# A change to a kernel

A Trainium2 kernel in raw Bass. Each change is traced through the code before it is run; then its result is given, and at the end why.

## The inputs

From the reference program:

~~~python
D_MODEL = 1024
BATCH = 1
SEQ = 256
DEPTH = 2
CHUNK = 64
Q_BLOCK = 128
N_MIXERS = 3
N_HEADS = 16
HEAD_DIM = D_MODEL // N_HEADS
INNER = N_HEADS * HEAD_DIM
IDX_HEADS = 8
IDX_DIM = 64
TOPK_MAX = 256
DIFF_HEADS = N_HEADS // 2
DIFF_DIM = HEAD_DIM
ROPE_THETA = 10000.0
LN_EPS = 1e-5
RMS_EPS = 1e-5
ALPHA = (2.0 * DEPTH) ** 0.25
BETA = (8.0 * DEPTH) ** -0.25
A_IN = 4 * INNER + IDX_HEADS * IDX_DIM + IDX_HEADS + IDX_DIM
B_IN = 4 * INNER
C_IN = 4 * INNER
N_MEM = 256
GRID_W = 64
EPS = 1e-6
FOURIER_GROUPS = 4
FOURIER_GROUP_DIM = D_MODEL // 8
FOURIER_WIDTH = FOURIER_GROUPS * FOURIER_GROUP_DIM
NA_HEADS = 4
NA_HEAD_DIM = D_MODEL // 8
NA_WIDTH = NA_HEADS * NA_HEAD_DIM
NA_KH = 8
NA_KW = 16
AB_IN_WIDTH = FOURIER_WIDTH + 3 * NA_WIDTH
AB_OUT_WIDTH = FOURIER_WIDTH + NA_WIDTH
CONV_WIDTH = 3
XA_HEADS = 4
XA_HEAD_DIM = D_MODEL // XA_HEADS
D_FF = 2 * D_MODEL
N_EVEN = (DEPTH + 1) // 2
N_ODD = DEPTH // 2
_drawn_inputs = setup_inputs
def setup_inputs(seed=0):
    out = dict(first_inputs(seed))
    for name, value in second_inputs(seed + 1).items():
        if name != "x":
            out[name + "_2"] = value
    return out
def setup_inputs(seed=0):
    import zlib
    import numpy as np
    out = dict(_drawn_inputs(seed))
    spreads = {}
    factors = {'rpb_2': 8.0, 'xa_norm_g_2': 3.354, 'ffn_conv_b_2': 3.534}
    for name, (base, spread) in spreads.items():
        noise = np.random.default_rng([zlib.crc32(name.encode()), seed]).standard_normal(out[name].shape)
        drawn = base * np.exp(spread * noise) if base else spread * noise
        out[name] = __import__('jax').numpy.asarray(drawn.astype(out[name].dtype))
    for name, factor in factors.items():
        out[name] = (out[name] * factor).astype(out[name].dtype)
    return out
~~~

## The kernel

This version passes the check below. Parts that the changes do not touch are left out, as marked.

~~~python
import math
from contextlib import ExitStack
import numpy as np
import concourse.bass as bass
from concourse import mybir
F32 = mybir.dt.float32
F32R = mybir.dt.float32r
ALU = mybir.AluOpType
ACT = mybir.ActivationFunctionType
P = 128
D = 1024
S = 256
KT = D // P
CW = 256
# ... lines 15 to 26 left out
XA_SCALE = float(CW) ** -0.5
# ... lines 28 to 45 left out
def schedule():
    phases, at, count = {}, 0, {"act": 0, "dve": 0}
    order = []
    def add(name, chunks, reader, outs=None, deep=1, wide=False, apart=False):
# ... lines 50 to 53 left out
        p.base = count[reader]
        p.end = p.base + p.outs
# ... lines 56 to 58 left out
        p.before = order[-2] if len(order) >= 2 else None
        p.pair = 0 if p.prev is None else p.prev.pair if p.prev.apart else 2 - p.prev.pair
# ... lines 61 to 81 left out
    add("kn", 2, "dve", apart=True)
    add("vn", 2, "act", wide=True)
    add("fourier", 0, "dve", 4)
    add("attN", 0, "dve", 4)
    add("oab", 4, "dve")
# ... lines 87 to 104 left out
PH, NCHUNK = schedule()
# ... lines 106 to 118 left out
TOKBASE = bases(("qi", 1), ("qa", 2), ("ka", 2), ("va", 2), ("vb0", 1), ("vb1", 1), ("zf", 1), ("vn", 1), ("vx0", 2), ("vx1", 2), ("fd1", 2))
XBASE = bases(*[(u, 4) for u in ("first", "B", "mix0", "xa0", "ffn0", "mix1", "xa1", "ffn1")])
GBASE = bases(("A", 8), ("B", 8), ("ffn0", 8), ("conv", 4), ("ffn1", 8))
YBASE = bases(("A", 8), ("B", 8), ("F", 4), ("N", 4), ("X0", 4), ("ffn0", 8), ("conv", 4), ("X1", 4), ("ffn1", 8))
UBASE = bases(("A", 16), ("N", 4), ("X0", 4), ("X1", 4))
OBASE = bases(("A", 16), ("B", 16), ("F", 4), ("N", 4), ("X0", 4), ("X1", 4))
CBASE = bases(("ffn0", 8), ("conv", 4), ("ffn1", 8))
GEBASE = bases(("ffn0", 8), ("ffn1", 8))
LBASE = bases(("gb", 4), ("qn", 2), ("kn", 2), ("qx0", 4), ("fu0", 8), ("cb", 4), ("cc", 4), ("qx1", 4), ("fu1", 8))
# ... lines 128 to 131 left out
def build(nc, w, xt, memt, vecs, cst, wkw, dft, rpb, gain, out):
    ctx = ExitStack()
    with ctx:
# ... lines 135 to 143 left out
        yy = sb("yy", [P, 2, 2 * KT, S], F32R)
        xh, xl = [xx[:, q, :, :] for q in range(2)]
        yh, yl = [yy[:, q, :, :] for q in range(2)]
# ... lines 147 to 170 left out
        banks = ctx.enter_context(nc.psum_tensor("banks", [P, 8, 512], F32))
        bank = [banks[:, i, :] for i in range(8)]
        k_scratch = nc.dram_tensor("k_scratch", [2, P, KT * S], F32, kind="Internal").ap()
        m_scratch = nc.dram_tensor("m_scratch", [2, P, KT * S], F32, kind="Internal").ap()
        def wk(i):
            return work[:, 512 * i:512 * i + 512]
        def wk3(i):
            return wk(i).rearrange("p (a b) -> p a b", a=2)
# ... lines 179 to 183 left out
        def b3(i):
            return bank[i][:, :].rearrange("p (a b) -> p a b", a=2)
# ... lines 186 to 198 left out
        EVEN, ODD = slice(0, P + 1), slice(P + 1, S)
        dft_s = gflat[:, 0:2 * S].rearrange("p (t n) -> p t n", t=2)
        dft_c = gflat[:, 2 * S:2 * S + 2 * P]
        def f_sums(a):
            return wk(10 + a % 2)[:, 0:S]
        def f_out(a):
            return wk(10 + a % 2)[:, S:2 * S]
# ... lines 206 to 209 left out
        FULL = (slice(0, S), slice(S, 2 * S))
        NEAR = (slice(0, P), slice(P, P + S))
        score, selneg = wk(8), wk(9)
        def rows(name):
            return NEAR if name == "A" else FULL
        def depth(name):
            return (3, 4, 5) if name == "A" else (2, 2, 3)
# ... lines 217 to 222 stand in the diff
        third = [qz[:, 12 + 2 * i:14 + 2 * i, :].rearrange("p a b -> p (a b)") for i in range(2)]
        fourth = [qz[:, 8 + 2 * i:10 + 2 * i, :].rearrange("p a b -> p (a b)") for i in range(2)]
        def turned(name, a):
            if name == "A":
                return (wk(4), wk(5), fourth[0], fourth[1])[a % 4]
            return wk(4 + a % 2)
        def turned_kept(name):
            return 4 if name == "A" else 2
        def z_kept(a):
            return (wk(2), wk(3), wk(6), wk(7), third[0])[a % 5]
        def z_args(a):
            return (wk(8), wk(9), third[1], fourth[0])[a % 4]
        def logit_bank(name, a):
            if name == "A":
                if a in (2, 3):
                    return bank[PH["attA"].pair + a % 2]
                if a >= 6:
# ... lines 240 to 245 stand in the diff
        cpad = [work[:, 516 * i:516 * i + 516].rearrange("p (a b) -> p a b", a=2) for i in range(2)]
        raw_full = [sem(f"raw_full{i}") for i in range(RAW_SLOTS)]
        first_half = sem("first_half")
        x_in = [sem(f"x_in{i}") for i in range(2)]
        const_in, kiw_in = sem("const_in"), sem("kiw_in")
        mem_in, m_saved, m_back = sem("mem_in"), sem("m_saved"), sem("m_back")
        k_saved, k_back = sem("k_saved"), sem("k_back")
# ... lines 253 to 255 left out
        act_evac, dve_evac = sem("act_evac"), sem("dve_evac")
        evac = {"act": act_evac, "dve": dve_evac}
# ... lines 258 to 266 left out
        t_full, t_evac, o_full = sem("t_full"), sem("t_evac"), sem("o_full")
        y_hi, g_lo, gated_b = sem("y_hi"), sem("g_lo"), sem("gated_b")
# ... lines 269 to 272 left out
        f_full, f_copied, f_mixed, f_joined = sem("f_full"), sem("f_copied"), sem("f_mixed"), sem("f_joined")
# ... lines 274 to 293 left out
        def _(sp):
# ... lines 295 to 318 left out
            for t in range(2):
                for b, done in enumerate((fin_act, fin_dve)):
                    sp.wait_ge(done, t + 1)
                    cols = slice(2 * CW * b, 2 * CW * b + 2 * CW)
# ... lines 323 to 327 left out
        def _(pe):
            def enter(p):
                if p.prev is not None and p.prev.apart:
                    pe.wait_ge(evac[p.prev.reader], p.prev.end - 1)
                elif p.before is not None:
                    pe.wait_ge(evac[p.before.reader], p.before.end)
            def first_tiles(name, operand, ready, tiles, halves=(0, 1)):
                p = PH[name]
                oh, ol = [operand[:, q, :, :] for q in range(2)]
                slot, b = p.n0 % 2, b3(p.pair)
                for k in tiles:
                    for j in halves:
                        if k == 0:
                            pe.wait_ge(lo_ready, 2 * p.n0 + j + 1)
                        if j == 0:
                            for which in ready(k):
                                pe.wait_ge(*which)
                        for q in range(3):
                            mm = pe.matmul(b[:, j, :], (wh, wl, wh)[q][:, slot, j, k * P:k * P + P], (oh, oh, ol)[q][:, k, :],
                                           start=k == 0 and q == 0 and j == 0, stop=k == KT - 1 and q == 2,
                                           skip_group_check=True)
                        if k == KT - 1:
                            mm.then_inc(w_used, 1)
            def project(name, operand, ready=None, hooks={}, tile0=0, done=0):
                p = PH[name]
                oh, ol = [operand[:, q, :, :] for q in range(2)]
                if not done:
                    enter(p)
                per = 2 * p.deep
                def round_(i, first, hooks=hooks, ready=ready, last=False):
                    for c in range(per):
# ... lines 359 to 362 left out
                        b = b3(p.pair + o)
                        if p.apart:
                            b = banks[:, p.pair ^ 2 * o:, :]
                            if first and o and eighths == 0:
                                pe.wait_ge(evac[p.prev.reader], p.prev.end)
                        k0 = eighths * KT
                        early = ready if o == 0 else None
                        if eighths == 0 and not first:
                            pe.wait_ge(evac[p.reader], 2 * i + (p.base + o - 1))
                        def product(k, q, j):
                            kk, part = tile0 + k0 + k, slice(j * P, j * P + P)
# ... lines 374 to 376 left out
                            if p.apart:
                                at = slice(S, 2 * S) if q == 2 and apart else slice(0, S)
# ... lines 379 to 390 left out
                        def steps(j, tiles):
                            if early:
                                for k in tiles:
# ... lines 394 to 397 left out
                            for k in tiles:
# ... lines 399 to 409 left out
                        if early:
                            for tiles in ((range(done, KT),) if done else (range(KT - 2), range(KT - 2, KT))):
                                for j in range(2):
                                    if tiles[0] == 0:
                                        split_wait(j)
                                    steps(j, tiles)
# ... lines 416 to 427 left out
                elif hooks or p.base < 2:
# ... lines 429 to 436 left out
                elif done:
# ... lines 438 to 442 left out
            def project_tokens(name, oh, ol, ready=None, hooks={}, tile0=0, order=(0, 1, 2)):
                p = PH[name]
                enter(p)
                for c in range(p.n):
                    n = p.n0 + c
                    slot = n % 2
                    for half in range(2):
# ... lines 450 to 456 left out
                        def product(t, e, q, last):
                            k = 4 * (c % 2) + 2 * half + e
                            mm = pe.matmul(bank[p.pair + t][:, :], (oh, oh, ol)[q][:, tile0 + k, t * P:t * P + P],
                                           (wh, wl, wh)[q][:, slot, half, e * 2 * CW:(e + 1) * 2 * CW],
# ... lines 461 to 466 left out
                        def free(t):
                            if c >= 2 and c % 2 == 0 and half == 0:
                                pe.wait_ge(evac[p.reader], p.base + c - 1 + t)
# ... lines 470 to 486 left out
            def turn_stream(t):
                if t:
                    pe.wait_ge(h_kept, t)
                else:
                    pe.wait_ge(t_evac, UBASE["X1"] + 4)
                    pe.wait_ge(dve_evac, PH["ox1"].end)
# ... lines 493 to 496 left out
            def project_last(ready):
                p = PH["fd1"]
                enter(p)
                for c in range(p.n):
                    n, block, at = p.n0 + c, c // 4, c % 4
                    slot = n % 2
                    if c == 4:
                        pe.wait_ge(evac[p.prev.reader], p.prev.end)
                    for half in range(2):
                        pe.wait_ge(lo_ready, 2 * n + half + 1)
                        for t in range(2):
                            for e in range(2):
# ... lines 509 to 512 left out
                                for q in range(3):
                                    mm = pe.matmul(bank[(p.pair ^ 2 * block) + t][:, :],
                                                   (yh, yh, yl)[q][:, k, t * P:t * P + P],
                                                   (wh, wl, wh)[q][:, slot, half, e * 2 * CW:(e + 1) * 2 * CW],
# ... lines 517 to 536 left out
            def y_ready(key, low, base, tiles):
                return lambda k: ((y_hi, YBASE[key] + k // tiles + 1), (low, base + k // tiles + 1))
            def mixer_ready(k):
                return ((y_hi, YBASE["F"] + k + 1),
                        (dve_evac, (PH["fourier"].base + k if k < 4 else PH["attN"].base + k - 4) + 1))
            def scores(name, a):
                u = UBASE[name] + a
                if a >= 2:
                    pe.wait_ge(s_read, 2 * (u - 1))
                if name[0] == "X":
                    pe.wait_ge(dve_evac, PH["qx" + name[1]].base + a + 1)
                for t in range(2):
                    part = slice(t * P, t * P + P)
                    if name == "N":
                        ops = [(qz[:, a, part], kt[:, a, :])]
                    else:
                        ops = [(qz[:, 2 * a + j, part], kt[:, 2 * a + j, :]) for j in range(2)]
                    for j, (l, r) in enumerate(ops):
                        mm = pe.matmul(bank[4 + a % 2][:, rows(name)[t]], l, r, start=(j == 0), stop=(j == len(ops) - 1))
                mm.then_inc(s_full, 1)
            def score_pair(*heads):
                u = UBASE["A"] + heads[-1]
                if heads[0] == 8:
                    pe.wait_ge(act_evac, PH["va"].end)
# ... lines 561 to 564 left out
                for t in range(2):
                    for a in heads:
                        r = slice(HD * (a % 2), HD * (a % 2) + HD)
# ... lines 568 to 581 left out
                        key = rows(name)[t].start + P * s
                        mm = pe.transpose(bank[6 + a % 2][:, at:at + P], pr[:, key:key + P], ident)
                mm.then_inc(t_full, 1)
            def soft_attention(name, heads, value_ops, group, p, values_in):
                u0 = UBASE[name]
                def turn(a):
                    turn_probs(name, a)
                def values(a):
# ... lines 590 to 598 stand in the diff
                def value_pair(a):
                    pe.wait_ge(t_evac, u0 + a + 2)
                    g = a // 2
                    if g >= 2:
                        pe.wait_ge(dve_evac, p.base + g - 1)
                    b = bank[p.pair + g % 2]
                    for late in range(2):
                        for head in (a, a + 1):
                            r, cols, pr = slice(HD * (head % 2), HD * (head % 2) + HD), slice(HD * head, HD * head + HD), turned(name, head)
                            if late:
                                pe.matmul(b[r, P:S], v[:, 1, cols], pr[:, S:S + P], start=False, stop=True).then_inc(o_full, 1)
# ... lines 610 to 612 left out
                if name == "A":
                    for t in range(EARLY, heads + sums):
                        if t >= OA_FROM and t % 2 and (t - OA_FROM) // 2 < OA_TILES:
                            if t == OA_FROM:
                                pe.wait_ge(act_evac, PH["va"].end)
                            first_tiles("oa", yy, y_ready("A", g_lo, GBASE["A"], 1), [(t - OA_FROM) // 2])
                        if t < heads + turns:
                            turn(t - turns)
                        if t == EARLY + 1:
                            pe.wait_ge(act_evac, PH[values_in].end)
                            pe.wait_ge(s_read, 2 * (u0 + 3) + 2)
                            enter(p)
                        if t % 2 and t + 1 < heads:
                            score_pair(t + 1, t + 2)
                        if t % 2 == 0:
                            value_pair(t - sums - 1)
                    return
# ... lines 630 to 635 stand in the diff
                        enter(p)
                        pe.wait_ge(act_evac, PH[values_in].end)
                    if t >= sums:
                        values(t - sums)
            def norm_hooks(name):
                return {(1, 0, 1): lambda: stats(name), (1, 1, 0): lambda: bcast(name)}
            def layer_norm_hooks(l):
                return {(0, 1, 2): lambda: sums("mean" + l), (2, 0, 7): lambda: stats("var" + l), (2, 1, 5): lambda: bcast("var" + l)}
# ... lines 644 to 653 left out
            def turn_unit(u):
# ... lines 655 to 658 left out
                for m in range(4):
                    at = S * (m % 2) + P * t
                    mm = pe.transpose(bank[6 + m // 2][:, at:at + P], wk(2 + u % 2)[:, m * P:m * P + P], ident)
                mm.then_inc(rope_turned, 1)
            def turn_keys():
                pe.wait_ge(rope_done, 3)
                for t in range(2):
                    mm = pe.transpose(bank[5][:, t * P:t * P + P], wk(2)[:, t * P:t * P + P], ident)
                mm.then_inc(rope_turned, 1)
            def indexer_heads(a):
# ... lines 669 to 673 left out
                for t in range(2):
                    for head in (a, a + 1):
                        r = slice(HD * (head % 2), HD * (head % 2) + HD)
# ... lines 677 to 697 left out
            project("ga", xx, hooks={(1, 0, 2): then((turn_unit, 8)), (1, 1, 3): then((turn_unit, 9)),
# ... lines 699 to 703 left out
            def second_scores():
                pe.wait_ge(act_evac, PH["ga"].end)
# ... lines 706 to 710 left out
            project("oa", yy, y_ready("A", g_lo, GBASE["A"], 1), done=OA_TILES)
            pe.wait_ge(m_lo, 4)
            project("kx0", yy, tile0=KT, hooks=layer_norm_hooks("0"))
            project("gb", xx, x_ready("B"))
            tri = c_("tri")
            LATE = slice(P, S)
            def z_scores(*heads):
                if heads[0] % 4 == 0:
                    pe.wait_ge(act_evac, PH["qkb"].base + heads[0] // 2 + 2)
                if heads[0] >= 2:
                    pe.wait_ge(z_neg, heads[-1] - 1)
                for late in range(2):
                    for a in heads:
                        b, r = logit_bank("B", a), slice(HD * (a % 2), HD * (a % 2) + HD)
# ... lines 725 to 730 left out
            def z_sums(a):
# ... lines 732 to 739 left out
                b, sp_ = bank[6 + a % 2], wk(4 + a % 2)
# ... lines 741 to 751 left out
            def z_values(a):
                if a in (0, 8):
                    pe.wait_ge(act_evac, PH["vb1" if a else "vb0"].end)
                pe.wait_ge(z_prob, a + 2)
                g = a // 2
                if g >= 2:
                    pe.wait_ge(dve_evac, pb.base + g - 1)
                b = bank[pb.pair + g % 2]
                for part in range(3):
                    for head in (a, a + 1):
                        r, cols, pr = slice(HD * (head % 2), HD * (head % 2) + HD), slice(HD * head, HD * head + HD), z_args(head)
# ... lines 763 to 766 left out
                        else:
                            pe.matmul(b[r, P:S], v[:, 1, cols], pr[:, S:S + P], start=False, stop=True).then_inc(o_full, 1)
# ... lines 769 to 780 left out
            project("qkb", xx, hooks=hooks)
# ... lines 782 to 792 left out
                    z_sums(t - 2)
                if t == B_LOOP:
                    z_values(8)
                if t % 2 == 0:
                    z_values(t - 6)
            project("ob", yy, y_ready("B", g_lo, GBASE["B"], 1))
            project("kx1", yy, tile0=KT, hooks=layer_norm_hooks("1"))
            project_tokens("zf", xh, xl, x_ready("mix0"), {(0, 1, 1): lambda: stats("mix0"), (1, 1, 0): lambda: bcast("mix0")})
# ... lines 801 to 813 stand in the diff
                for t in range(2):
                    mm = pe.matmul(bank[6 + g % 2][:, 0:S], u_tok[:, t, g * P:g * P + P], dft_s[:, t, :],
                                   start=(t == 0), stop=(t == 1))
                mm.then_inc(f_full, 1)
            def f_channels(g):
                pe.wait_ge(f_copied, g + 1)
                if g >= 2:
                    pe.wait_ge(f_mixed, g - 1)
# ... lines 822 to 836 stand in the diff
                    project("cc", xx)
                    project("cu", xx)
                    pe.wait_ge(m_back, 32)
                project_tokens("vx" + l, yh, yl, tile0=KT)
                if l == "1":
                    project("oc", yy, y_ready("conv", g_lo, GBASE["conv"], 2))
                def first_scores(a, l=l):
                    if a == 0:
                        pe.wait_ge(k_back, 16 * int(l) + 16)
                        pe.wait_ge(rb_ready, RBS["xa" + l] + 1)
                    scores("X" + l, a)
                project("qx" + l, xx, x_ready("xa" + l),
                        hooks={**norm_hooks("xa" + l), (2, 1, 3): lambda: first_scores(0),
# ... lines 850 to 856 stand in the diff
                if l == "0":
                    project("fg0", xx)
                    project("fd0", yy, y_ready("ffn0", g_lo, GBASE["ffn0"], 2))
                else:
                    project("fg1", xx, hooks={(0, 1, 2): lambda: turn_stream(0), (1, 1, 2): lambda: turn_stream(1)})
                    project_last(y_ready("ffn1", g_lo, GBASE["ffn1"], 2))
        @block.scalar
        def _(act):
            chain = Chain(act, chain_act)
            def hi(h_):
# ... lines 867 to 875 left out
                act.activation(wh[:, n % 2, j, :], raw[:, n % RAW_SLOTS, j, :], ACT.Copy).then_inc(hi_ready, 1)
            def chunks(name, evacuate=None, split=0, last=None, hold=False, skip=0, between={}, low=None):
                p = PH[name]
                for c in range(p.n):
# ... lines 880 to 887 left out
                    if low is not None:
                        act.wait_ge(w_used, 2 * n + 2)
                        act.activation(low[:, 2 * c:2 * c + 2, :], apart(p, c)[1], ACT.Copy).then_inc(low_out, 1)
                    if p.wide and evacuate is not None:
                        if c % 2 and c // 2 >= skip:
                            for t in range(2):
# ... lines 894 to 897 left out
                                evacuate(c // 2, t, bank[p.pair + t][:, :])
                    elif c % p.deep == p.deep - 1 and evacuate is not None:
                        if p.reader == "act":
                            act.wait_ge(w_used, 2 * n + 2)
                        evacuate(c // p.deep, b3(p.pair + c // p.deep % 2))
            def rope_raw(u, t, b):
                if u >= 2:
                    act.wait_ge(rope_done, unit_done(u - 2))
                act.activation(wk(4 + u % 2), b, ACT.Copy).then_inc(act_evac, 1)
            def rope_keep(turned, dst):
                act.wait_ge(rope_turned, turned)
                for i in range(2):
                    ins = act.activation(dst[:, 2 * i:2 * i + 2, :], b3(6 + i), ACT.Copy)
# ... lines 911 to 916 left out
            def x_high(c, gain):
                if gain is None:
                    ins = act.activation(xh[:, 2 * c:2 * c + 2, :], h[:, 2 * c:2 * c + 2, :], ACT.Copy)
                else:
                    for m in (2 * c, 2 * c + 1):
                        ins = act.activation(xh[:, m, :], h[:, m, :], ACT.Copy, scale=vc(gain, m))
                ins.then_inc(x_hi, 1)
            def residual(name, stat, gain, split=0):
                p = PH[name]
                for c in range(p.n):
# ... lines 927 to 934 left out
                    if complete(p, c):
                        act.wait_ge(dve_evac, p.base + o + 1)
# ... lines 937 to 944 left out
            def spread(name, dst=rb):
                act.wait_ge(bc_full, POW[name] + 1)
                act.activation(dst[:, :], bank[5][:, 0:S], ACT.Copy).then_inc(rb_ready, 1)
            def exponentials(name, t):
                u = UBASE[name] + t
                held = 5 if name == "A" else 3
                if t >= held:
                    act.wait_ge(t_full, u - held + 1)
                for q in range(2):
                    act.wait_ge(s_read, 2 * u + q + 1)
                    act.activation(probs(name, t)[:, rows(name)[q]], wk(t % 2)[:, rows(name)[q]], ACT.Exp,
                                   bias=nmax[:, u, q:q + 1], scale=-1.0,
                                   accum_out=esum[:, u, q:q + 1]).then_inc(e_done, 1)
            def turned_out(name, a):
                act.wait_ge(t_full, UBASE[name] + a + 1)
                if a >= turned_kept(name):
                    act.wait_ge(o_full, OBASE[name] + a - turned_kept(name) + 1)
                n = 3 * P if name == "A" else 4 * P
                act.activation(turned(name, a)[:, 0:n], bank[6 + a % 2][:, 0:n], ACT.Copy).then_inc(t_evac, 1)
            def soft_attention(name, heads, high, lag, start=1):
                copies = depth(name)[1]
                for t in range(start, heads + lag):
                    if copies <= t < heads + copies:
                        turned_out(name, t - copies)
                    if t < heads:
                        exponentials(name, t)
                    high(t)
                hi(2 * PH["att" + name].n0 + 2)
            def relu(a):
# ... lines 974 to 976 left out
                act.activation(wk(6 + a % 2)[:, 0:P + S], bank[4 + a % 2][:, 0:P + S], ACT.Relu,
                               scale=HD ** -0.5).then_inc(rel_ready, 1)
            def keep_indexer():
                rope_keep(2, qi)
                act.wait_ge(rope_turned, 3)
                act.activation(ki, bank[5][:, 0:S], ACT.Copy).then_inc(rope_kept, 1)
# ... lines 983 to 1007 left out
            def columns(c):
                return slice(2 * CW * c, 2 * CW * c + 2 * CW)
            def v_copy(c, t, b):
                act.activation(v[:, t, columns(c)], b, ACT.Copy).then_inc(act_evac, 1)
            def k_copy(c, b):
                act.activation(kt[:, 2 * c:2 * c + 2, :], b, ACT.Copy).then_inc(act_evac, 1)
            def gate(c, b):
                act.activation(gt[:, 2 * c:2 * c + 2, :], b, ACT.Silu).then_inc(act_evac, 1)
            def ga(c, b):
                gate(c, b)
                for m in (2 * c, 2 * c + 1):
                    ins = act.activation(yh[:, KT + m, :], m_raw[:, m, :], ACT.Copy, scale=vc("mem", m))
# ... lines 1020 to 1029 left out
            chunks("va", va, hold=True, between={
                (0, 1): lambda: spread("mem", rb_m), (1, 1): lambda: exponentials("A", 0),
                (2, 0): lambda: exponentials("A", 1), (2, 1): lambda: exponentials("A", 2),
                (3, 0): lambda: exponentials("A", 3), (3, 1): lambda: (exponentials("A", 4), turned_out("A", 0))})
            soft_attention("A", NH, lambda t: None, 7, start=EARLY)
            act.wait_ge(dve_evac, PH["attA"].end)
            act.wait_ge(y_hi, YBASE["A"] + 7)
            act.activation(yh[:, 7, :], wk(11)[:, 0:S], ACT.Copy).then_inc(y_hi, 1)
            act.wait_ge(m_lo, 4)
            act.dma_start(m_scratch[0], yh[:, KT:, :].bitcast(F32).rearrange("p k s -> p (k s)")).then_inc(m_saved, 16)
            act.dma_start(m_scratch[1], yl[:, KT:, :].bitcast(F32).rearrange("p k s -> p (k s)")).then_inc(m_saved, 16)
# ... lines 1041 to 1058 left out
            def shifted(l, tiles, gain, stat):
                i = int(l)
                for m in tiles:
# ... lines 1062 to 1069 left out
            def saving(l, evacuate):
                def f(c, *where):
                    evacuate(c, *where)
                    if c == 0 and where[:-1] != (0,):
                        act.wait_ge(dve_evac, PH["kx" + l].end)
                        act.dma_start(k_scratch[int(l)], kt[:, :, :].rearrange("p k s -> p (k s)")).then_inc(k_saved, 16)
                return f
            def q_scaled(c, b):
                act.activation(qz[:, 2 * c:2 * c + 2, :], b, ACT.Copy, scale=HD ** -0.5).then_inc(act_evac, 1)
            def silu(c):
                act.wait_ge(dve_evac, PH["gb"].base + c + 1)
                g = gt[:, 2 * c:2 * c + 2, :]
                act.activation(g, g, ACT.Silu).then_inc(gated_b, 1)
            def keys_out():
                act.wait_ge(dve_evac, PH["kx0"].end)
# ... lines 1085 to 1090 left out
            act.activation(tri_r[:, :], c_("tri"), ACT.Copy).then_inc(tri_ready, 1)
            act.wait_ge(filled, 1)
            act.activation(ones_r[:, :], ones[:, :], ACT.Copy).then_inc(tri_ready, 1)
# ... lines 1094 to 1096 left out
            def z_soft(t):
                z = wk(t % 2)[:, 0:ZW]
# ... lines 1099 to 1129 left out
            act.wait_ge(o_full, OBASE["B"] + NH)
# ... lines 1131 to 1134 left out
            def scaled_tokens(dst):
                def f(c, t, b):
                    act.wait_ge(st_pow, POW["mix0"] + 1)
                    act.activation(dst[:, t, columns(c)], b, ACT.Copy, scale=rt[:, t:t + 1]).then_inc(act_evac, 1)
                return f
            def memory_values(c, t, b):
                act.activation(v[:, t, columns(c)], b, ACT.Copy, scale=rt_m[:, t:t + 1]).then_inc(act_evac, 1)
            chunks("zf", saving("1", scaled_tokens(u_tok)))
            spread("mix0")
            chunks("qn", low=qz)
# ... lines 1145 to 1159 stand in the diff
                    if a >= 2:
                        act.wait_ge(f_joined, a - 1)
                    act.activation(f_sums(a), bank[pf.pair + a % 2][:, 0:S], ACT.Copy).then_inc(f_mixed, 1)
                if g >= 2:
                    a = g - 2
                    act.wait_ge(f_joined, a + 1)
                    act.activation(yh[:, a, :], f_out(a), ACT.Copy).then_inc(y_hi, 1)
            def plain_high(name, heads, tiles, first):
                p = PH["att" + name]
                def f(t):
                    if t >= 4:
# ... lines 1171 to 1177 stand in the diff
            residual("oab", "xa0", "xa0")
            def stream_turned(t):
                act.wait_ge(h_turned, t + 1)
                for b in range(2):
                    ins = act.activation(z_tok[:, t, columns(b)], bank[6 + b][:, :], ACT.Copy)
                ins.then_inc(h_kept, 1)
            def last():
                p = PH["fd1"]
                for c in range(p.n):
# ... lines 1187 to 1189 left out
                    if c % 4 == 3:
                        b = c // 4
                        for t in range(2):
                            act.wait_ge(dve_evac, p.base + 2 * b + t + 1)
                            act.activation(wk(t), z_tok[:, t, columns(b)], ACT.Square, scale=D ** -0.5,
                                           accum_out=ssq[:, t, b:b + 1]).then_inc(ssq_ready, 1)
                for t in range(2):
                    act.wait_ge(fin_pow, t + 1)
                    o = out_tok[:, t, columns(0)]
                    act.activation(o, o, ACT.Copy, scale=rt[:, t:t + 1]).then_inc(fin_act, 1)
            def products(key, name, l=None, meanwhile=None):
                p = PH[name]
                taps, tiles = ("fconv" + l, 16) if l else ("conv_c", 8)
                def centre(c):
                    cv, cp = wk3(3 + c % 2), cpad[c % 2]
                    if l:
                        act.wait_ge(dve_evac, p.base + c + 1)
# ... lines 1207 to 1210 left out
                    for j in range(2):
                        m = 2 * c + j
                        if l:
                            ins = act.activation(cv[:, j, :], cp[:, j, 1:S + 1], ACT.Identity, scale=vc(taps, tiles + m),
                                                 bias=vc("fbias" + l, m))
                        else:
                            ins = act.activation(cv[:, j, :], cp[:, j, 1:S + 1], ACT.Copy, scale=vc(taps, tiles + m))
                    ins.then_inc(centre_ready, 1)
                def gelu(c):
# ... lines 1220 to 1224 left out
                    act.activation(wk(5 + c % 2), wk(3 + c % 2), ACT.Gelu).then_inc(ge_ready, 1)
                def high(c):
                    act.wait_ge(pf_ready, CBASE[key] + c + 1)
                    act.activation(yh[:, 2 * c:2 * c + 2, :], wk3(7 + c % 2), ACT.Copy).then_inc(y_hi, 1)
# ... lines 1229 to 1250 left out
            for l in "01":
                if l == "1":
# ... lines 1253 to 1255 left out
                    for part, y_ in enumerate((yh, yl)):
# ... lines 1257 to 1261 left out
                    def first_memory_values():
                        for t in range(2):
# ... lines 1264 to 1267 left out
                            memory_values(0, t, bank[PH["vx1"].pair + t][:, :])
# ... lines 1269 to 1275 left out
                chunks("qx" + l, spreading("xa" + l), hold=True, low=qz,
                       between={(3, 1): lambda: exponentials("X" + l, 0)})
                soft_attention("X" + l, 4, plain_high("X" + l, 4, 2, 0), 4)
# ... lines 1279 to 1286 left out
        def _(dve):
# ... lines 1288 to 1300 left out
            def chunks(name, evacuate=None, between=None, split=0, middle=None, hold=False, after=None, ahead=None):
                p = PH[name]
                for c in range(p.n):
# ... lines 1304 to 1313 left out
                    if c % p.deep == p.deep - 1 and evacuate is not None:
                        dve.wait_ge(w_used, 2 * n + 2)
                        evacuate(c // p.deep, apart(p, c) if p.apart else b3(p.pair + c // p.deep % 2))
                    if between is not None:
                        between(c)
            def rotated(src, dst, cos, sin, heads, done):
                if done:
                    dve.wait_ge(rope_done, done)
                a, b = [wk(i)[:, 0:heads * HD].rearrange("p (h i) -> p h i", i=HD) for i in range(2)]
                both(dve.tensor_tensor(a, src, cos, ALU.mult), dve.tensor_tensor(b, src, sin, ALU.mult))
                for q in range(2):
                    to, frm = slice(32 * q, 32 * q + 32), slice(32 - 32 * q, 64 - 32 * q)
                    ins = dst(a[:, :, to], b[:, :, frm], to)
                ins.then_inc(rope_done, 1)
            def rotate(u):
# ... lines 1329 to 1335 left out
                out = wk(2 + u % 2).rearrange("p (h i) -> p h i", i=HD)
                def table(a):
                    return a[:, u % 2, :].unsqueeze(1).broadcast_to([P, 8, HD])
                rotated(wk(4 + u % 2).rearrange("p (h i) -> p h i", i=HD),
                        lambda a, b, to: dve.tensor_tensor(out[:, :, to], a, b, ALU.add), table(cosT), table(sinT), 8,
                        unit_done(u) - 1)
            def rotate_keys():
# ... lines 1343 to 1346 left out
                out = wk(2)[:, 0:2 * P].rearrange("p (t d i) -> p t d i", t=2, d=2)
# ... lines 1348 to 1371 left out
            def residual(name, use, gain, alpha=None, split=0):
                p = PH[name]
                for c in range(p.n):
# ... lines 1375 to 1380 left out
                    if complete(p, c):
                        o = place(p, c)[0]
                        dve.wait_ge(w_used, 2 * n + 2)
                        hc, b = h[:, 2 * o:2 * o + 2, :], b3(p.pair + o % 2)
                        if p.apart:
# ... lines 1386 to 1388 left out
                            dve.tensor_tensor(hc, parts[-1], hc, ALU.add).then_inc(dve_evac, 1)
                        elif alpha is None:
                            dve.tensor_tensor(hc, b, hc, ALU.add).then_inc(dve_evac, 1)
                        else:
                            hf = hc.rearrange("p a b -> p (a b)")
                            dve.scalar_tensor_tensor(hf, hf, alpha, bank[p.pair + o % 2][:, :], ALU.mult,
                                                     ALU.add).then_inc(dve_evac, 1)
                if use is not None:
                    x_low(3, use, gain)
            def logits(name, t, bias, scale):
# ... lines 1399 to 1402 left out
                for q in range(2):
                    at = rows(name)[q]
                    dve.tensor_tensor_reduce(wk(t % 2)[:, at], logit_bank(name, t)[:, at], bias[:, at],
# ... lines 1406 to 1415 left out
            def soft_attention(name, heads, bias, scale, extra, lag, start=2, done=1):
                for t in range(start, heads + lag):
# ... lines 1418 to 1422 left out
                    elif done < t < heads + 1:
                        normalise(name, t - 1)
                    extra(t)
                if name == "A":
                    dve.wait_ge(y_hi, YBASE["A"] + 8)
                    dve.wait_ge(g_lo, GBASE["A"] + 7)
                    dve.tensor_tensor(yl[:, 7, :], wk(11)[:, 0:S], yh[:, 7, :].bitcast(F32), ALU.subtract).then_inc(g_lo, 1)
                lo(2 * PH["att" + name].n0 + 2)
            def gated(key, p, lag):
                def f(t):
                    if t >= lag and (t - lag) % 2 == 0 and (t - lag) // 2 < 8:
                        g = (t - lag) // 2
                        dve.wait_ge(o_full, OBASE[key] + 2 * g + 2)
# ... lines 1436 to 1438 left out
                            dve.wait_ge(gated_b, g // 2 + 1)
                        dve.tensor_tensor(wk(10 + g % 2)[:, 0:S], bank[p.pair + g % 2][:, 0:S], gt[:, g, :],
                                          ALU.mult).then_inc(dve_evac, 1)
                return f
            def plain_low(name, tiles, first):
                p = PH["att" + name]
                def f(t):
                    if t >= 4:
# ... lines 1447 to 1453 stand in the diff
            x_low(0, "first", None)
            x_low(1, "first", None)
            lo(1)
            x_low(2, "first", None)
            x_low(3, "first", None)
            lo(2)
            def add_head(a):
                dve.wait_ge(rel_ready, a + 1)
                for t in range(2):
# ... lines 1463 to 1467 left out
                    dve.scalar_tensor_tensor(score[:, NEAR[t]], wk(6 + a % 2)[:, NEAR[t]], wi[:, t, a:a + 1],
# ... lines 1469 to 1487 left out
            def memory_low(c):
                dve.wait_ge(m_hi, c + 1)
                for m in (2 * c, 2 * c + 1):
                    ins = dve.scalar_tensor_tensor(yl[:, KT + m, :], m_raw[:, m, :], vc("mem", m),
                                                   yh[:, KT + m, :].bitcast(F32), ALU.mult, ALU.subtract)
# ... lines 1493 to 1508 left out
            def layer_norm(l, filler, use, gain):
                i = int(l)
                p = PH[filler]
                for c in range(p.n):
# ... lines 1513 to 1537 left out
                    dve.tensor_tensor(kt[:, 2 * c:2 * c + 2, :], b3(p.pair + c % 2),
                                      rb_m[:, :].unsqueeze(1).broadcast_to([P, 2, S]), ALU.mult).then_inc(dve_evac, 1)
            residual("oa", None, None, ALPHA)
            layer_norm("0", "kx0", "B", None)
            def gates_summed(c, b):
                dve.wait_ge(low_out, LBASE["gb"] + c + 1)
                g = gt[:, 2 * c:2 * c + 2, :]
                dve.tensor_tensor(g, b[0], g, ALU.add).then_inc(dve_evac, 1)
# ... lines 1546 to 1554 left out
            def z_sum(t):
# ... lines 1556 to 1561 left out
                dve.scalar_tensor_tensor(wk(4 + t % 2)[:, 0:ZW], z_kept(t)[:, 0:ZW], 0.0, wk(t % 2)[:, 0:ZW],
                                         ALU.max, ALU.add).then_inc(z_sp, 1)
            def z_argument(a):
                dve.wait_ge(c_full, a + 1)
                if a >= 4:
                    dve.wait_ge(o_full, OBASE["B"] + a - 3)
# ... lines 1568 to 1591 left out
            def times_rb(dst, name=None, low=None):
                def f(c, b):
# ... lines 1594 to 1600 left out
                    dve.tensor_tensor(d, b, rb[:, :].unsqueeze(1).broadcast_to([P, 2, S]), ALU.mult).then_inc(dve_evac, 1)
# ... lines 1602 to 1607 left out
            chunks("kn", times_rb(kt, low="kn"))
            chunks("vn", hold=True)
            dve.wait_ge(bias_ready, 8)
            for a in range(2):
                logits("N", a, nabias_of(a), NA_SCALE)
            for a in range(2):
                normalise("N", a)
            pf = PH["fourier"]
            for g in range(5):
                if g < 4:
                    dve.wait_ge(f_mixed, g + 1)
                    if g >= 2:
                        dve.wait_ge(y_hi, YBASE["F"] + g - 1)
                        dve.wait_ge(dve_evac, pf.base + g - 1)
# ... lines 1622 to 1625 left out
                if g >= 1:
                    a = g - 1
                    dve.wait_ge(y_hi, YBASE["F"] + a + 1)
                    dve.tensor_tensor(yl[:, a, :], f_out(a), yh[:, a, :].bitcast(F32), ALU.subtract).then_inc(dve_evac, 1)
            soft_attention("N", 4, lambda a: nabias_of(a), NA_SCALE, plain_low("N", 1, 4), 4, done=2)
            residual("oab", "xa0", "xa0")
            def convolution(key, c, taps, tiles):
# ... lines 1633 to 1636 left out
                for j in range(2):
                    ins = dve.scalar_tensor_tensor(cv[:, j, :], cp[:, j, 2:S + 2], vc(taps, 2 * tiles + 2 * c + j),
# ... lines 1639 to 1645 left out
            def last_low(key, c):
                dve.wait_ge(y_hi, YBASE[key] + c + 1)
                dve.wait_ge(g_lo, GBASE[key] + c)
                dve.tensor_tensor(yl[:, 2 * c:2 * c + 2, :], wk3(7 + c % 2), yh[:, 2 * c:2 * c + 2, :].bitcast(F32),
                                  ALU.subtract).then_inc(g_lo, 1)
            def convolved(name, key, evacuate, taps, tiles):
                p = PH[name]
                for c in range(p.n):
                    n = p.n0 + c
                    lo(2 * n + 3)
                    if c >= 1:
                        convolution(key, c - 1, taps, tiles)
                    lo(2 * n + 4)
                    dve.wait_ge(w_used, 2 * n + 2)
                    evacuate(c, b3(p.pair + c % 2))
                if key == "conv":
                    lo(2 * (p.n0 + p.n) + 3)
                    lo(2 * (p.n0 + p.n) + 4)
                    convolution(key, p.n - 1, taps, tiles)
                    lo(2 * (p.n0 + p.n) + 5)
                else:
                    convolution(key, p.n - 1, taps, tiles)
# ... lines 1668 to 1672 left out
            def last():
                p = PH["fd1"]
                def cols(b):
                    return slice(2 * CW * b, 2 * CW * b + 2 * CW)
                def add_up(b, t):
# ... lines 1678 to 1681 left out
                    dve.tensor_tensor(z_tok[:, t, cols(b)], bank[(p.pair ^ 2 * b) + t][:, :], z_tok[:, t, cols(b)],
                                      ALU.add).then_inc(dve_evac, 1)
                def with_gain(b, t):
                    dve.wait_ge(dve_evac, p.base + 2 * b + t + 1)
# ... lines 1686 to 1713 left out
            for l in "01":
                if l == "1":
# ... lines 1716 to 1719 left out
                    def scaled(c, b):
                        if c >= 2:
                            dve.wait_ge(gate_in, c - 1)
                        dve.tensor_tensor(wk3(5 + c % 2), b, rb[:, :].unsqueeze(1).broadcast_to([P, 2, S]),
                                          ALU.mult).then_inc(dve_evac, 1)
# ... lines 1725 to 1747 left out
                def gate_chunk(c, b):
                    dve.tensor_tensor(cpad[c % 2][:, :, 1:S + 1], b, rb[:, :].unsqueeze(1).broadcast_to([P, 2, S]),
                                      ALU.mult).then_inc(dve_evac, 1)
# ... lines 1751 to 1756 left out
        def _(pool):
# ... lines 1758 to 1774 left out
            def stream(name):
                def source(c):
                    pool.wait_ge(dve_evac, PH[name].base + c + 1)
# ... lines 1778 to 1786 left out
            def gated_parts(key, g):
                pool.wait_ge(dve_evac, PH["att" + key].base + g + 1)
                pool.tensor_copy(yh[:, g, :], wk(10 + g % 2)[:, 0:S]).then_inc(y_hi, 1)
                pool.wait_ge(y_hi, YBASE[key] + g + 1)
# ... lines 1791 to 1796 left out
            def product_low(key, c):
                pool.wait_ge(y_hi, YBASE[key] + c + 1)
# ... lines 1799 to 1807 left out
            def pads(name):
                pool.wait_ge(o_full, OBASE[name] + 4)
# ... lines 1810 to 1841 left out
            for c in range(5):
                if c < 4:
                    pool.wait_ge(dve_evac, PH["cu"].base + c + 1)
# ... lines 1845 to 1876 left out
    before = np.concatenate([p[:, None] < s[None, :], p[:, None] < p[None, :]], 1)
# ... lines 1878 to 1960 left out
~~~

## The check

Each version is built for the chip and then run in the instruction-level simulator with its race detector on. The run must end, and the outputs must be finite and agree with the reference within bounds. A version can fail by a data race, a semaphore race, a deadlock, NaN or inf, wrong values, a read of memory that it has not written, or a refusal by the build. The simulator fills memory that was never written with NaN and refuses most reads of bytes that still belong to an earlier tile.

## Change 1, to the kernel above

~~~diff
--- before.py
+++ after.py
@@ -217,6 +217,7 @@
         def probs(name, a):
             return wk((2, 3, 6, 7, 8)[a % 5] if name == "A" else (2, 3, 6)[a % 3])
         EARLY = 5
+        OAB_TILES = 2
         OA_FROM, OA_TILES = 9, 4
         FIRST_HALF, B_EARLY, B_LOOP = 5, 11, 15
         IN_PARTS = 13
@@ -240,6 +241,9 @@
                     return (bank[4], bank[5], bank[PH["va"].pair + 1])[a % 3]
                 return bank[4 + a % 2]
             return bank[4 + a % 2]
+        def value_bank(name, a):
+            pair = PH["att" + name].pair
+            return b3((pair, pair + 1, (2 - pair) + 1, 5)[a])[:, 0:1 if name == "N" else 2, :]
         def apart(p, o):
             q = p.pair ^ 2 * (o % 2)
             return banks[:, q:q + 2, 0:S], banks[:, q:q + 2, S:2 * S]
@@ -590,9 +594,9 @@
                     u = u0 + a
                     pe.wait_ge(t_evac, u + 1)
                     g = a // group
-                    if a % group == 0 and g >= 2:
-                        pe.wait_ge(dve_evac, p.base + g - 1)
-                    for o, sl in value_ops(a, p.pair + g % 2):
+                    if a == 2:
+                        pe.wait_ge(dve_evac, PH["fourier" if name == "N" else "q" + name.lower()].end)
+                    for o, sl in value_ops(a):
                         pe.matmul(o, v[:, 0, sl], wk(4 + a % 2)[:, 0:S], start=True, stop=False)
                         mm = pe.matmul(o, v[:, 1, sl], wk(4 + a % 2)[:, S:2 * S], start=False, stop=True)
                     mm.then_inc(o_full, 1)
@@ -630,6 +634,9 @@
                 for t in range(2, heads + sums):
                     if t < heads:
                         scores(name, t)
+                    if name == "N" and t == 4:
+                        pe.wait_ge(dve_evac, PH["fourier"].end)
+                        first_tiles("oab", yy, mixer_ready, range(OAB_TILES))
                     if turns <= t < heads + turns:
                         turn(t - turns)
                     if t == sums:
@@ -801,13 +808,9 @@
             project("qn", xx)
             project("kn", xx)
             project_tokens("vn", xh, xl)
-            pe.wait_ge(dve_evac, PH["kn"].end)
-            for a in range(2):
-                scores("N", a)
             pe.wait_ge(act_evac, PH["zf"].end)
             pe.wait_ge(dft_in, 16)
             pf = PH["fourier"]
-            enter(pf)
             def f_tokens(g):
                 if g >= 2:
                     pe.wait_ge(f_copied, g - 1)
@@ -822,15 +825,19 @@
                 b = bank[pf.pair + g % 2]
                 pe.matmul(b[:, EVEN], dft_c[:, 0:P], wk(8 + g % 2)[:, EVEN], start=True, stop=True)
                 pe.matmul(b[:, ODD], dft_c[:, P:S], wk(8 + g % 2)[:, ODD], start=True, stop=True).then_inc(o_full, 1)
-            for g in range(5):
-                if g < 4:
-                    f_tokens(g)
-                if g >= 1:
-                    f_channels(g - 1)
+            pe.wait_ge(dve_evac, PH["kn"].end)
+            for a in range(2):
+                f_tokens(a)
+                scores("N", a)
+            enter(pf)
+            for g in range(1, 5):
+                f_channels(g - 1)
+                if g < 3:
+                    f_tokens(g + 1)
             pn = PH["attN"]
             soft_attention("N", 4,
-                           lambda a, b: [(bank[b][:, 0:S], slice(P * a, P * a + P))], 1, pn, "vn")
-            project("oab", yy, mixer_ready)
+                           lambda a: [(value_bank("N", a)[:, 0, :], slice(P * a, P * a + P))], 1, pn, "vn")
+            project("oab", yy, mixer_ready, done=OAB_TILES)
             for l in "01":
                 if l == "1":
                     project("cb", xx, x_ready("mix1"), hooks=norm_hooks("mix1"))
@@ -850,7 +857,8 @@
                                (3, 1, 3): lambda: first_scores(1)})
                 pa = PH["attX" + l]
                 soft_attention("X" + l, 4,
-                               lambda a, b: [(b3(b)[:, j, :], slice(CW * a + P * j, CW * a + P * j + P)) for j in range(2)],
+                               lambda a, l=l: [(value_bank("X" + l, a)[:, j, :], slice(CW * a + P * j, CW * a + P * j + P))
+                                               for j in range(2)],
                                1, pa, "vx" + l)
                 project("ox" + l, yy, y_ready("X" + l, dve_evac, pa.base, 2))
                 project("fu" + l, xx, x_ready("ffn" + l), hooks=norm_hooks("ffn" + l))
@@ -1145,15 +1153,18 @@
             act.wait_ge(k_saved, 32)
             chunks("kn", low=kt)
             chunks("vn", scaled_tokens(v), hold=True)
-            for t in range(2):
-                exponentials("N", t)
             pf = PH["fourier"]
-            for g in range(6):
-                if g < 4:
-                    act.wait_ge(f_full, g + 1)
-                    if g >= 2:
-                        act.wait_ge(o_full, OBASE["F"] + g - 1)
-                    act.activation(wk(8 + g % 2)[:, 0:S], bank[6 + g % 2][:, 0:S], ACT.Copy).then_inc(f_copied, 1)
+            def copied(g):
+                act.wait_ge(f_full, g + 1)
+                if g >= 2:
+                    act.wait_ge(o_full, OBASE["F"] + g - 1)
+                act.activation(wk(8 + g % 2)[:, 0:S], bank[6 + g % 2][:, 0:S], ACT.Copy).then_inc(f_copied, 1)
+            for g in range(2):
+                copied(g)
+                exponentials("N", g)
+            for g in range(1, 6):
+                if 2 <= g < 4:
+                    copied(g)
                 if 1 <= g < 5:
                     a = g - 1
                     act.wait_ge(o_full, OBASE["F"] + a + 1)
@@ -1171,7 +1182,7 @@
                         a = t - 4
                         act.wait_ge(o_full, OBASE[name] + a + 1)
                         act.activation(yh[:, first + tiles * a:first + tiles * a + tiles, :],
-                                       b3(p.pair + a % 2)[:, 0:tiles, :], ACT.Copy).then_inc(y_hi, 1)
+                                       value_bank(name, a), ACT.Copy).then_inc(y_hi, 1)
                 return f
             soft_attention("N", 4, plain_high("N", 4, 1, 4), 4, start=2)
             act.dma_start(kt[:, :, :].rearrange("p k s -> p (k s)"), k_scratch[0]).then_inc(k_back, 16)
@@ -1447,7 +1458,7 @@
                         a = t - 4
                         m = slice(first + tiles * a, first + tiles * a + tiles)
                         dve.wait_ge(y_hi, YBASE[name] + a + 1)
-                        dve.tensor_tensor(yl[:, m, :], b3(p.pair + a % 2)[:, 0:tiles, :], yh[:, m, :].bitcast(F32),
+                        dve.tensor_tensor(yl[:, m, :], value_bank(name, a), yh[:, m, :].bitcast(F32),
                                           ALU.subtract).then_inc(dve_evac, 1)
                 return f
             lo(0)
~~~

### Trace

1. Hunks in order.
   - `OAB_TILES = 2`.
   - `value_bank(name, a)` maps four heads to banks pair, pair+1, (2-pair)+1 and 5.
   - `values` drops the reuse wait on `p.base + g - 1` and adds one at `a == 2`.
   - At N's `t == 4`, `first_tiles("oab", ...)` is inserted for tiles 0 and 1.
   - PE interleaves `f_tokens(0/1)` with `scores("N", 0/1)`, moves `enter(pf)`, and passes `done=OAB_TILES`.
   - The X lambda uses `value_bank`.
   - ACT moves its copies ahead of and between the N exponentials.
   - `plain_high` and `plain_low` read `value_bank`.

2. Bank numbers. Let kn.pair be k. kn is `apart`, so it covers banks 0 to 3 and vn.pair = k. By the rule `2 - p.prev.pair`, fourier is 2-k, attN is k and oab is 2-k. With k = 0, N's values go to banks 0, 1, 3, 5. The early oab product goes to bank 2. Fourier used banks 2 and 3, scores use 4 and 5, and transposes use 6 and 7.

3. Values 0 and 1 of N, banks k and k+1. vn held them. PE waits `act_evac, PH[values_in].end` before the first `values`. Nothing writes them a second time in the phase, so the dropped wait `p.base + g - 1` protected a reuse that no longer exists.

4. Value 2 of N, bank (2-k)+1, last held fourier g = 1 and g = 3. ACT copies it (`f_mixed`), and DVE joins later. The wait is `dve_evac` at fourier.end. The last of those four increments is DVE's subtract for a = 3, after `y_hi` F+4, which ACT issues after its `f_sums(3)` read and after `f_joined` 4. ACT's read of the bank is ordered.

5. Value 3, bank 5. `scores("N", 3)` wrote it at t = 3. Could DVE still be reading it? `values(3)` waits `t_evac, u + 1`. That follows ACT's `turned_out(3)`, which waits `t_full`, the transposes of head 3's probabilities. ACT's exponentials for head 3 waited `s_read, 2 * u + q + 1`, so the logits read is finished. There is no head 5 to overwrite the value.

6. Who writes bank 5 next? For N, `project("oab")` has no hooks, and its first chunk consumes tile 7 after `mixer_ready(7)`: y_hi N+4 and dve_evac attN.base+4. That covers ACT's and DVE's reads of value 3. For X, `ox` waits likewise on `pa.base + 4` before the `fu` norm hooks come.

7. oab chunk 1 uses bank (2-k)+1, where value 2 sits. A first-round chunk 1 shows no evacuation wait. In chunk 0, `range(done, KT)` becomes 2..7 and waits for tile 7's readiness, so DVE has read all four values before chunk 1 starts on the in-order PE. ox chunk 1 is covered the same way.

8. The X phases. `low=qz` with `apart(p, c)[1]` shows qx is apart, so attX.pair = qx.pair and (2-pair)+1 belongs to its last odd chunk. `enter` waits only end-1. Value 2 would meet the last chunk, but the `a == 2` wait becomes `PH["qx0"].end` or `PH["qx1"].end`. ACT's low read would be covered through DVE's wait on `low_out`; that wait is among the left-out lines of `times_rb`. Values 0 and 1 need only the even chunk at banks pair and pair+1, released by end-1.

9. Early oab product. `first_tiles` writes bank 2-k, fourier's g = 0 and 2, after `dve_evac` fourier.end. k = 0, q = 0, j = 0 has start set and clears the bits of that 2 KiB bank; j = 1 then overwrites on clear bits. PSUM bits are cleared per bank and quadrant, as the Trainium skill's PSUM page says. Values 1, 2 and 3 start groups in banks k+1, (2-k)+1 and 5 only, so the partial sum in 2-k survives until `project(..., done=2)` continues at tile 2. The `elif done:` body is left out; oa uses it with done 4, and the printed `range(done, KT)` is general.

10. Weights for it. Could the wait `lo_ready, 2 * n0 + 2` hang? attN has no chunks, so its n0 is oab's. The last vn chunk is n0-1. `convolved` shows DVE does `lo(2n+3)` = 2*n0+1 in chunk n; with `hold`, the deferred one is 2n+4 = 2*n0+2, done at the end of soft attention. Halves 2*n0 and 2*n0+1 exist already. `w_used` is incremented only at k = 7, so its count does not move early.

11. Could fourier.end at t = 4 hang? PE before it: f_tokens 0, scores 0, f_tokens 1, scores 1, then channels 0, tokens 2, channels 1, tokens 3, channels 2, channels 3, scores 2, turn 0, scores 3, turn 1, `values(0)`. turn 0 needs normalise 0, which DVE does before fourier. `values(0)` needs `turned_out(0)`, which ACT runs after its own fourier. scores 3 waits on s_read of head 1, also before DVE's fourier. DVE's fourier needs only f_mixed, y_hi and its own counts. The copy back into SBUF of scores 2 and 3 is not needed by fourier. No cycle.

12. The ACT order: copied(0), exp(0), copied(1), exp(1). exp(0) needs scores 0, issued after tokens 0; copied(1) needs f_full 2. f_tokens(1) waits for nothing of ACT; f_tokens(2) waits f_copied 1. Then g = 1: sums 0, needing channels 0, with f_copied 1. g = 2: copied(2) waits f_full 3 and o_full F+1, both available since tokens 2 follow channels 0. g = 3: copied(3) waits f_full 4 and o_full F+2. The last channels(3) waits f_copied 4 and f_mixed 2. The chain runs through, and the four copies total as before.

13. `copied(0)` used to follow exp(1), hence DVE's `bias_ready` 8. It now writes wk(8) sooner. B's reads of wk(8) and wk(9) by PE are finished under ACT's `o_full, OBASE["B"] + NH`. Whether the pool uses wk(8) or wk(9) as scratch for the bias lies in left-out lines; nothing printed says so. The N working set printed is wk 0 to 6, separate from 8 to 11.

14. Bank 6/7 reuse: `f_tokens(0/1)` now precede scores, still after zf.end and kn.end. turn 0 comes after channels 3, which waited f_copied 4, so fourier's contents are out.

15. Shapes. `value_bank("N", a)` is [P, 1, S] against yh's one-tile slice; X gives [P, 2, S] against two. `[:, 0, :]` gives [P, S] F32, inside one 2 KiB bank. DVE takes one PSUM input (the value) beside SBUF yh, which is legal. `value_ops(a)` has one argument at both call sites; the lambda binds `l=l`. `"q" + name.lower()` gives qx0 and qx1.

16. Removed waits elsewhere: `enter(pf)` waits dve_evac kn.end, also given directly, so its move loses nothing before the first fourier-bank write. `pads` waits o_full +4, now possibly sooner, but the wk buffers are by then read by PE; only value banks remain to be read.

17. Weighing. No printed line gives a fault. The riskiest new access is value 2 in the other pair's second bank, beside the open oab group; it is closed by the `a == 2` wait and by chunk 0's tile 7 readiness before chunk 1. The left-out pool code around wk(8) is the residual doubt. A pass is forecast.

Verdict before the run: it passes the check (chance of passing: 83 in 100).

### Result

The version passed the check. It also gave the right result on a Trainium2 chip.

## Why change 1 passed

A near version failed with a data race:

~~~text
PsumBankConflict: PSUM bank conflict (core 0): PE WRITE(banks) and the earlier Activation READ(banks) both use PSUM bank 0, partitions 0-31, and nothing orders them: the earlier instruction is Activation instruction #387 and engine PE is only synchronized with Activation instructions through #386.
Prior Instruction I-7247 : ACT Activation wait:S[o_full]>=37 out=[dt.float32r@yy_set+1024:[[8192, 128], [1, 256]]] in=[dt.float32@banks_set:[[4096, 128], [1, 256]], 0, 1, 0] func=ActivationFunctionType.Copy  update:S[y_hi]++1
[cut]
~~~

From that version to this one:

~~~diff
--- before.py
+++ after.py
@@ -244,7 +244,5 @@
         def value_bank(name, a):
             pair = PH["att" + name].pair
-            if name == "N":
-                return b3(pair + a % 2)[:, a // 2:a // 2 + 1, :]
-            return b3((pair, pair + 1, PH["o" + name.lower()].pair + 1, pair)[a])
+            return b3((pair, pair + 1, (2 - pair) + 1, 5)[a])[:, 0:1 if name == "N" else 2, :]
         def apart(p, o):
             q = p.pair ^ 2 * (o % 2)
@@ -597,8 +595,6 @@
                     pe.wait_ge(t_evac, u + 1)
                     g = a // group
-                    if name[0] == "X" and a == 2:
-                        pe.wait_ge(dve_evac, PH["q" + name.lower()].end)
-                    if name[0] == "X" and a == 3:
-                        pe.wait_ge(dve_evac, p.base + 1)
+                    if a == 2:
+                        pe.wait_ge(dve_evac, PH["fourier" if name == "N" else "q" + name.lower()].end)
                     for o, sl in value_ops(a):
                         pe.matmul(o, v[:, 0, sl], wk(4 + a % 2)[:, 0:S], start=True, stop=False)
~~~

It holds because no N value bank is written again while ACT or DVE may still read it. `value_bank` returns `(pair, pair + 1, (2 - pair) + 1, 5)[a]`. With the message's bank 0 as `pair`, that is banks 0, 1, 3 and 5.

The near version used `b3(pair + a % 2)[:, a // 2:a // 2 + 1, :]` for N. Heads 0 and 2 shared bank 0 in different columns, and both its bank-reuse waits in `values` began with `name[0] == "X"`.

The message's read waits `S[o_full]>=37`. `OBASE["N"]` is 16+16+4 = 36, so this is head 0. Its output offset 1024 is 4*256, tile 4 of `yh`. The PE write is not named, but it fits `values(2)`: its `t_evac` wait reaches ACT's `turned_out("N", 2)`, the ACT instruction just before this read at `t == 4`, which matches "only synchronized ... through #386", and it has no wait on the read itself, #387.

The deciding rule is that two engines must be ordered per bank and 32-partition quadrant, whatever the columns. The message and the Trainium skill's PSUM page agree.

Head 2 now takes bank 3, last used by `fourier`, and `pe.wait_ge(dve_evac, PH["fourier" ...].end)` orders it. Head 3's bank 5 is free once its probabilities are turned. Chunk 1 of `oab` reuses bank 3 only after chunk 0 waited for tile 7, whose counts include every value read.

The near version on a chip: not run.

The trace in hindsight. The forecast was right. Step 3 decided it: banks 0 and 1 get no second write in the phase, so the dropped `p.base + g - 1` guarded nothing. Steps 4, 5 and 7 close banks 3 and 5 and the handover to `oab`.



Step 8 rested on the unseen `add` for `qx` and on left-out lines of `times_rb`. Step 9 rested on the left-out `elif done:` body, step 10 on an inferred `n0`, and step 13 on unseen pool code. The simulator pass settles these for the checker: no race on `wk(8)` and no hang. The chip run gave the right result too.

To carry over. When a PSUM reuse wait is dropped because outputs were moved, list the physical bank of each output and find the wait before any second write to it. Different columns of one bank do not separate a PE write from another engine's read.
